# A change to a kernel

A Trainium2 kernel in raw Bass. Each change is traced through the code before it is run; then its result is given, and at the end why.

## The inputs

From the reference program:

~~~python
D_MODEL = 1024
BATCH = 1
SEQ = 2048
DEPTH = 1
CHUNK = 64
N_MIXERS = 3
PLE_DIM = 256
D_FF = 4 * D_MODEL
NORM_EPS = 1e-6
SSM_GROUP = 16
SSM_GROUPS = D_MODEL // SSM_GROUP
SSM_STATE = 64
DT_MIN = 1e-3
DT_MAX = 1e-1
CONV_WIDTH = 3
FOX_HEAD_DIM = 64
FOX_HEADS = D_MODEL // FOX_HEAD_DIM
Q_BLOCK = 128
N_SSM_LAYERS = len(range(0, DEPTH, N_MIXERS))
N_CONV_LAYERS = len(range(1, DEPTH, N_MIXERS))
N_FOX_LAYERS = len(range(2, DEPTH, N_MIXERS))
D_MIX = D_MODEL
EPS = 1e-6
NEG = -1e30
ATT_HEAD_DIM = 64
D_ATT = D_MIX // 4
ATT_HEADS = D_ATT // ATT_HEAD_DIM
ATT_LEFT_CHUNKS = 8
ATT_BAND = (ATT_LEFT_CHUNKS + 1) * CHUNK
MAX_REL = 128
N_REL = 2 * MAX_REL + 1
D_ML = D_MIX // 2
ML_HEADS = 4
ML_HEAD_DIM = D_ML // ML_HEADS
ML_CONV = 4
D_CONV = D_MIX - D_ATT - D_ML
CONV_WIDTH_2 = 31
IN_SIZES = (D_ATT, D_ATT, D_ATT, D_ATT,
            D_ML, D_ML, D_ML, D_ML, D_ML,
            ML_HEADS, ML_HEADS,
            D_CONV, D_CONV, D_CONV)
def setup_inputs(seed=0):
    out = dict(first_inputs(seed))
    for name, value in second_inputs(seed + 1).items():
        if name != "x":
            out[name + "_2"] = value
    return out
def setup_inputs(seed=0):
    import zlib
    import numpy as np
    out = dict(_drawn_inputs(seed))
    spreads = {}
    factors = {'norm_ple': 2.747, 'ssm_lam_re': 8.0, 'ml_b_i_2': 5.173}
    for name, (base, spread) in spreads.items():
        noise = np.random.default_rng([zlib.crc32(name.encode()), seed]).standard_normal(out[name].shape)
        drawn = base * np.exp(spread * noise) if base else spread * noise
        out[name] = __import__('jax').numpy.asarray(drawn.astype(out[name].dtype))
    for name, factor in factors.items():
        out[name] = (out[name] * factor).astype(out[name].dtype)
    return out
~~~

## The kernel

This version passes the check below. Parts that the changes do not touch are left out, as marked.

~~~python
from contextlib import ExitStack
import concourse.bass as bass
from concourse import mybir
ALU = mybir.AluOpType
ACT = mybir.ActivationFunctionType
AX = mybir.AxisListType
F32 = mybir.dt.float32
F32R = mybir.dt.float32r
P = 128
SEQ = 2048
D = 1024
EPS = 1e-6
# ... lines 13 to 17 left out
def tools(nc, ctx):
# ... lines 19 to 23 left out
    def sb(name, shape, dt=F32):
        return ctx.enter_context(nc.sbuf_tensor(name, shape, dt))
    def ps(name, shape):
        return ctx.enter_context(nc.psum_tensor(name, shape, F32))
    def sem(name):
        held.append(nc.alloc_semaphore(name))
        return held[-1]
# ... lines 31 to 33 left out
NP = 32
# ... lines 35 to 38 left out
QS = 2
NS = NP // QS
TB4 = 4
HALF = NP // 2
# ... lines 43 to 49 left out
    sb, ps, sem = tools(nc, ctx)
# ... lines 51 to 408 left out
def s5_states(nc, env, d, ctx):
    sb, ps, sem = tools(nc, ctx)
    U, Win, aT, xs = env["U"], env["Win"], env["aT"], env["xs"]
    SC, SU = 8, NCH // 8
    t1 = sb("s5_t1", [P, 2, NP, SU])
# ... lines 414 to 499 left out
    sb, ps, sem = tools(nc, ctx)
# ... lines 501 to 600 left out
    sb, ps, sem = tools(nc, ctx)
# ... lines 602 to 634 left out
NB = 2
TB = SEQ // NB
KD = D // P
F_GROUPS, F_TILES = 8, 4
N_GLU, N_MLP, N_PLE, N_FM, N_TM = 2 * KD, F_GROUPS * 2 * F_TILES, KD + 2, 20, 14
TILE_MLP = N_GLU
TILE_PLE = TILE_MLP + N_MLP
TILE_FM = TILE_PLE + N_PLE
TILE_TM = TILE_FM + N_FM
N_TILE = TILE_TM + N_TM
JOB_STAT1 = N_GLU
JOB_MLP = JOB_STAT1 + 1
JOB_STAT2 = JOB_MLP + F_GROUPS * (F_TILES + KD)
# ... lines 648 to 651 left out
JOB_TM = JOB_GI + 2
TM_COLS = [256, 512, 512, 512]
# ... lines 654 to 659 stand in the diff
KINDS += ["tm"] * (TM_JOBS[0] + TM_JOBS[1]) + ["tm_sigmoid"] * TM_JOBS[2] + ["tm_silu"] * TM_JOBS[3]
BY_ACT = [k in ("c_b", "silu", "tm_sigmoid", "tm_silu") for k in KINDS]
before = lambda j, by_act: sum(b == by_act for b in BY_ACT[:j])
# ... lines 663 to 680 left out
GAIN_OF = [0, 1, 3]
XADD_OF = [0, KD * F_GROUPS, KD + KD * F_GROUPS]
N_XADD = KD + KD * F_GROUPS + KD
assert N_TILE % 2 == 0 and N_JOB % 4 == 0
def dense(nc, env, d, ctx):
    ctx.callback(env["held"].close)
    sb, ps, sem = tools(nc, ctx)
    ident, eps = env["ident"], env["eps"]
    halves = lambda v: v.rearrange("p (a b) -> p a b", a=2)
    X = sb("X", [P, KD, TB])
    x_at = nc.sbuf_base - KD * TB * 4
    Tt = sb("Tt", [P, KD, TB])
# ... lines 693 to 716 stand in the diff
    c_w, c_b = sb("d_cw", [P, 2, C_TAPS]), sb("d_cb", [P, 2])
    gains = sb("gains", [P, 4, KD])
    gwr = sb("gwr", [P, KD, 8])
    gwh, gwl = sb("gwh", [P, KD, 8], F32R), sb("gwl", [P, KD, 8], F32R)
    GH = [FH[:].rearrange("p a b -> p (a b)").rearrange("p (k n) -> p k n", k=KD), None]
    GL = [FL[:].rearrange("p a b -> p (a b)").rearrange("p (k n) -> p k n", k=KD), None]
# ... lines 723 to 735 stand in the diff
    half = lambda n: slice(n * (TB // 2), (n + 1) * (TB // 2))
    ph_done, pl_done, gh_done, gl_done, ones_set = sem("ph_done"), sem("pl_done"), sem("gh_done"), sem("gl_done"), sem("ones_set")
# ... lines 738 to 741 left out
    with nc.Block() as block:
        @block.sync
        def _(sp):
# ... lines 745 to 748 left out
            def load(w, tile, s, n):
                free, at = (w + 1, tile) if n == 0 else (sp.snap(w + 1), sp.snap(tile, min_val=0, max_val=N_TILE - 1))
# ... lines 751 to 755 left out
            for tb in range(NB):
                tok = tb * TB
                for s in range(2):
                    load(tb * N_TILE + 2 + s, 2 + s, s, 0)
                sp.dma_start(X[:], d["x_feat"][:, :, tok:tok + TB].rearrange("k p n -> p k n")).then_inc(ld_x, 16)
# ... lines 761 to 767 stand in the diff
                        load(tb * N_TILE + 2 * i + s, 2 * i + s, s, 1)
                if tb + 1 < NB:
                    for s in range(2):
                        load(tb * N_TILE + N_TILE + s, s, s, 0)
                    sp.wait_ge(job_done, N_JOB * tb + (JOB_TM + sum(TM_JOBS[:3])))
                    sp.dma_start(YR[:], d["y_hi"][:, :, tok + TB:tok + 2 * TB].rearrange("k p n -> p k n")).then_inc(ld_y, 16)
# ... lines 774 to 777 left out
                sp.wait_ge(job_done, N_JOB * tb + N_JOB)
        @block.scalar
# ... lines 780 to 786 stand in the diff
                act.wait_ge(raw_loaded[s], 16 * w2 + 16)
                act.copy(dst, WR[s][:]).then_inc(hi_done, 1)
            def whi(w2, s):
                hi(w2, s, WH[s][:])
            act.wait_ge(ld_g, 32)
            act.copy(gwh[:], gwr[:]).then_inc(gh_done, 1)
            for s in range(2):
                whi(0, s)
            for tb in range(NB):
                job0, w0 = tb * N_JOB, tb * (N_TILE // 2)
# ... lines 797 to 846 left out
                act.preload_act_table_set("natural_log_exp_and_others")
# ... lines 848 to 867 stand in the diff
                for i in range(2):
                    hi(w0 + (TILE_PLE + 2) // 2, i, FH[:, 2 + i])
                act.wait_ge(ld_p, 16 * tb + 16)
                for k in range(2):
                    act.copy(FH[:, k], Tt[:, k]).then_inc(ph_done, 1)
# ... lines 873 to 888 left out
                def store_rows(i):
                    ks = X_PARTS[i]
# ... lines 891 to 901 left out
                def take(j):
                    src, fn = ps4[slot_of(j)][:], ACT.Sigmoid if KINDS[j] in ("c_b", "tm_sigmoid") else ACT.Silu
# ... lines 904 to 915 left out
                def store(j):
# ... lines 917 to 928 left out
                    elif KINDS[j] == "gi":
                        n = j - GI_AT
                        dst, src = d["gi"][:, tb * TB + n * (TB // 2):tb * TB + (n + 1) * (TB // 2)], v[0:8, 0]
                    else:
                        g, n = group_of(j)
                        per = TB // TM_JOBS[g]
                        dst = d["tm"][tb * TB + n * per:tb * TB + (n + 1) * per, sum(TM_COLS[:g]):sum(TM_COLS[:g + 1])]
                        dst = dst.rearrange("(t p) n -> p t n", p=P)
                        src = flat(v[:]).rearrange("p (t n) -> p t n", n=TM_COLS[g])
# ... lines 938 to 969 left out
        def _(pool):
# ... lines 971 to 976 stand in the diff
                pool.wait_ge(hi_done, w + 1)
                pool.tensor_tensor(dst, raw, src.bitcast(F32), ALU.subtract).then_inc(raw_free, 1)
            def wlo(w, s):
                lo(w, s, WL[s][:], WH[s][:], WR[s][:])
            for s in range(2):
# ... lines 982 to 1002 stand in the diff
                    pool.wait_ge(ph_done, 2 * tb + k + 1)
                    pool.tensor_tensor(FL[:, k], Tt[:, k], FH[:, k].bitcast(F32), ALU.subtract).then_inc(pl_done, 1)
# ... lines 1005 to 1010 stand in the diff
                for i in range(N_TM):
                    g = 0 if i < 2 else (i + 2) // 4
                    c = (i if i < 2 else (i - 2) % 4) * P
                    lo(w0 + (TILE_TM + i), i % 2, GL[g % 2][:, :, c:c + P], GH[g % 2][:, :, c:c + P],
                       WR[i % 2][:].rearrange("p (k n) -> p k n", k=KD))
                if tb + 1 < NB:
                    for s in range(2):
                        wlo(w0 + (N_TILE + s), s)
                    for n in range(2):
                        for k in range(KD):
                            pool.wait_ge(yh_done, 16 * tb + 8 * n + k + 1)
                            pool.tensor_tensor(AL[:, k, half(n)], YR[:, k, half(n)], AH[:, k, half(n)].bitcast(F32),
                                               ALU.subtract).then_inc(yl_done, 1)
        @block.vector
        def _(dve):
# ... lines 1026 to 1032 stand in the diff
            dve.memset(mx_tail[:], 0.0).then_inc(mc, 1)
            dve.sem_inc(conv_out, 1)
# ... lines 1035 to 1037 left out
            dve.tensor_tensor(gains[:, 3], gains[:, 2], gains[:, 3], ALU.mult).then_inc(tails_set, 1)
            dve.wait_ge(tails_set, 2)
            for tb in range(NB):
                job0 = tb * N_JOB
                def mix(job, base, m, s):
# ... lines 1043 to 1049 left out
                    xm = X[:, bass.ds(m, 1), :].rearrange("p o (a n) -> p (o a) n", a=2)
# ... lines 1051 to 1056 left out
                def add_up(n, acc):
                    dve.wait_ge(sq_done, 32 * tb + (n + 1))
                    first = n % 8 == 0 if n < 16 else n < 18
                    if first:
                        dve.tensor_copy(acc, square_at(n)).then_inc(acc_done, 1)
                    else:
                        dve.wait_ge(acc_done, 32 * tb + n)
                        dve.tensor_tensor(acc, acc, square_at(n), ALU.add).then_inc(acc_done, 1)
                def lo_part(i, k):
# ... lines 1066 to 1071 stand in the diff
                def last_norms():
                    dve.wait_ge(r_done, 4 * tb + 3)
                    dve.wait_ge(acc_done, 32 * tb + 32)
                    dve.tensor_tensor(V[0][:], R1, R1, ALU.mult).then_inc(rr_done, 1)
                    dve.wait_ge(rr_done, 2 * tb + 1)
                    dve.wait_ge(job_done, job0 + (JOB_STAT3 + 2))
# ... lines 1078 to 1094 left out
                for k in range(KD - 2):
                    lo_part(0, k)
                for k in range(KD - 2, KD):
                    add_up(k, halves(RB[:]))
# ... lines 1099 to 1137 stand in the diff
                def convolve(j, i):
                    x, out, m0 = MX[:, i % 2], V[j % 2], MC_INC * 8 * tb + MC_INC * i + 1
                    tail = slice(TB, TB + M_TAPS - 1)
                    dve.wait_ge(mc, m0)
                    dve.wait_ge(conv_out, 8 * tb + (i + 1))
                    dve.tensor_tensor(halves(x[:, M_TAPS - 1:]), ps4[slot_of(j)][:], halves(RB[:]), ALU.mult).then_inc(copied, 1)
# ... lines 1144 to 1146 left out
                    for k in range(M_TAPS):
                        xk = halves(x[:, k:k + TB])
                        dve.wait_ge(mc, m0 + (k + 1))
                        if k == 0:
                            step = dve.tensor_scalar(out[:], xk, m_w[:, i, 0:1], m_b[:, i:i + 1], ALU.mult, ALU.add)
                        else:
                            step = dve.scalar_tensor_tensor(out[:], xk, m_w[:, i, k:k + 1], out[:], ALU.mult, ALU.add)
                        step.then_inc(conv_out if k == M_TAPS - 1 else mc, 1)
                    dve.tensor_copy(mx_tail[:, i], x[:, tail]).then_inc(mc, 1)
                def add_tap(n):
                    k, t = n // 2, n % 2
                    xk = CU[:, t, k:k + TB]
                    if k == 0:
                        dve.wait_ge(cu_done, CU_INC * tb + 3 * t + 3)
                        step = dve.tensor_scalar(CV[:, t], xk, c_w[:, t, 0:1], c_b[:, t:t + 1], ALU.mult, ALU.add)
                    else:
                        dve.wait_ge(tap, N_TAP * tb + (n - 1))
                        step = dve.scalar_tensor_tensor(CV[:, t], xk, c_w[:, t, k:k + 1], CV[:, t], ALU.mult, ALU.add)
                    step.then_inc(tap, 1)
                taps = 0
                for j in range(N_COPY):
                    if not BY_ACT[j]:
                        dve.wait_ge(job_done, job0 + (JOB_FM + j + 1))
                    src = ps4[slot_of(j)]
# ... lines 1171 to 1217 left out
        def _(pe):
# ... lines 1219 to 1228 left out
            def two_by_parts(jobs, k_tiles, ah, al, wait, between=None):
                for ks in (range(k_tiles - 1), (k_tiles - 1,)):
                    for q, (slot, wh, wl) in enumerate(jobs):
                        for n, t in enumerate(halves_of):
                            for k in ks:
                                if n == 0 and q == 0:
                                    wait(k)
                                for i, (l, r) in enumerate(((wh(k), ah[:, k, t]), (wh(k), al[:, k, t]), (wl(k), ah[:, k, t]))):
                                    last = pe.matmul(ps4[slot][:, n], l, r, start=(k == 0 and i == 0),
                                                     stop=(k == k_tiles - 1 and i == 2))
                        if k_tiles - 1 in ks:
                            last.then_inc(job_done, 1)
                    if between and k_tiles - 1 not in ks:
                        between()
# ... lines 1243 to 1260 left out
            def job(slot, k_tiles, wh, wl, ah, al):
                for n in range(2):
                    last = product(ps4[slot][:, n], k_tiles, lambda k: three(wh, wl, ah, al, k, half(n)))
                last.then_inc(job_done, 1)
            def tile(s, at=0):
                return (lambda k: WH[s][:, (at + k) * P:(at + k + 1) * P]), (lambda k: WL[s][:, (at + k) * P:(at + k + 1) * P])
            def stat(slot, count, acc=RB[:]):
                pe.wait_ge(acc_done, count)
# ... lines 1269 to 1274 stand in the diff
                pe.wait_ge(copied, N_BY_DVE * tb + 4)
                pe.wait_ge(gated, N_BY_ACT * tb + 1)
                for n in range(2):
                    for j in range(2):
                        if n == 0:
                            pe.wait_ge(raw_free, w0 + (j + 3))
# ... lines 1281 to 1289 left out
                with pe.Fori(1, N_GLU // 4) as b:
                    for j in range(4):
                        pe.wait_ge(raw_free, w0 + 4 * b + (j + 3))
                        pe.wait_ge(mix_done if j % 2 else sg_done, 16 * tb + 2 * b + (j // 2 + 1))
                        job(j, KD, *tile(j % 2), AH, AL)
# ... lines 1295 to 1300 stand in the diff
                        two_by_passes([((JOB_MLP + f) % 4, *tile(f % 2), lambda f=f: pe.wait_ge(raw_free, w1 + (3 + f)))
                                       for f in range(2)], KD, AH, AL,
                                      lambda k: pe.wait_ge(ah_done, 24 * tb + (k + 1)),
                                      lambda k: pe.wait_ge(al_done, 24 * tb + (k + 1)),
# ... lines 1305 to 1326 stand in the diff
                gate01 = [((JOB_PLE + 2 * m) % 4, *tile(m)) for m in range(2)]
                def gate_part(m, ks):
                    slot, wh, wl = gate01[m]
                    for n, t in enumerate(halves_of):
# ... lines 1331 to 1406 left out
A_HEADS, A_DIM = 4, 64
A_TILES = A_HEADS * A_DIM // P
QB = 128
N_QB = SEQ // QB
WIN = 512 + QB
# ... lines 1412 to 1429 left out
    sb, ps, sem = tools(nc, ctx)
    ident, eps, rows = env["ident"], env["eps"], env["rows"]
    env["weights"] = ExitStack()
    env["wh"] = wh = nc.alloc_sbuf_tensor_at("o_wh", [P, KD, D], F32R, offset=nc.sbuf_top)
    env["wl"] = wl = env["weights"].enter_context(nc.sbuf_tensor("o_wl", [P, KD, D], F32R, side="right"))
# ... lines 1435 to 1458 left out
    sq_done, ms_done, ln_done, r_done, qk_done, spare_free = (
        sem(f"at_{n}") for n in ("sq_done", "ms_done", "ln_done", "r_done", "qk_done", "spare_free"))
    corner_done = sem("at_corner_done")
    s_done, b_done, n_done, e_done, t_done, p_done, pv_done, rc_done, zr_done, m_done, may_add = (
        sem(f"at_{n}") for n in ("s_done", "b_done", "n_done", "e_done", "t_done", "p_done", "pv_done", "rc_done", "zr_done",
                                 "m_done", "may_add"))
# ... lines 1465 to 1576 left out
            def copy(u, g):
                act.wait_ge(t_done, 2 * u + g + 1)
                if u >= 2:
                    act.wait_ge(pv_done, u - 1)
                nb = n_keys(u)
                act.copy(pT[:, u % 2, g, 0:nb], t_ps[:, 0:nb * QB].rearrange("p (t n) -> p t n", n=QB)).then_inc(p_done, 1)
# ... lines 1583 to 1751 left out
MC = 128
N_MC = SEQ // MC
M_SCALE = float(P) ** -0.5
M_W = M_HEADS * P
CW = P + 1
LG = 2
N_MIXED = KD
N_AM = KD - C_TILES
OT = P
# ... lines 1761 to 1763 left out
        sb, ps, sem = tools(nc, ctx)
# ... lines 1765 to 1770 left out
        self.ld, self.a_done, self.v_done, self.st, self.turned, self.tok_done = (
            sem(f"m_{n}") for n in ("ld_gates", "a_done", "v_done", "st_rows", "turned", "tok_done"))
# ... lines 1773 to 1788 left out
        a_done, v_done = self.a_done, self.v_done
# ... lines 1790 to 1799 left out
        n, v_done = [0], self.v_done
# ... lines 1801 to 1855 left out
def mlstm_chunks(nc, env, d, ctx):
# ... lines 1857 to 1861 left out
    sb, ps, sem = tools(nc, ctx)
    ident, eps, rows = env["ident"], env["eps"], env["rows"]
    H, R = M_HEADS, rows.n
# ... lines 1865 to 1868 left out
    ks = sb("m_ks", [P, 2, H, LG * MC])
# ... lines 1870 to 1896 left out
    cols = lambda c: slice(c % LG * MC, (c % LG + 1) * MC)
    landed = lambda c: 16 * (c // (2 * LG) + 1)
    names = ("e w wcp qp dm s kt sd kw num upd c neg den rec h hm sq rn r h2 h3 x om").split()
    S = {n: sem(f"m_{n}_done") for n in names}
    (e_done, w_done, wcp_done, qp_done, dm_done, s_done, kt_done, sd_done, kw_done, num_done, upd_done, c_done,
     neg_done, den_done, rec_done, h_done, hm_done, sq_done, rn_done, r_done, h2_done, h3_done, x_done, om_done) = S.values()
# ... lines 1903 to 2130 left out
    sb, ps, sem = tools(nc, ctx)
    ident, wh, wl = env["ident"], env["wh"], env["wl"]
# ... lines 2133 to 2228 left out
def tiles(w, cols, k_tiles=None):
# ... lines 2230 to 2243 left out
    glu, w1, w2 = a["ssm_w_glu"][0], a["mlp_w1"][0], a["mlp_w2"][0]
# ... lines 2245 to 2249 left out
    for fg in range(F_GROUPS):
# ... lines 2251 to 2318 left out
~~~

## The check

Each version is built for the chip and then run in the instruction-level simulator with its race detector on. The run must end, and the outputs must be finite and agree with the reference within bounds. A version can fail by a data race, a semaphore race, a deadlock, NaN or inf, wrong values, a read of memory that it has not written, or a refusal by the build. The simulator fills memory that was never written with NaN and refuses most reads of bytes that still belong to an earlier tile.

## Change 1, to the kernel above

~~~diff
--- before.py
+++ after.py
@@ -654,6 +654,12 @@
 TM_JOBS = [2, 4, 4, 4]
 N_JOB = JOB_TM + sum(TM_JOBS)
 N_COPY = N_JOB - JOB_FM
+N_OPS, WB = 14, 2 * P
+OP1 = {"T1": 0, "B11": 1}
+OP2 = {"T2": 0, "T4": 1, "T3": 2, "B21": 3, "B22": 4}
+F_OPS, F_SQ, F_T = 9, 5, 8
+RIGHT = {1: ("W11", "B11"), 2: ("W12", "B21"), 3: ("S4", "B22"), 4: ("W22", "T4"), 5: ("S1", "T1"), 6: ("S2", "T2"), 7: ("S3", "T3")}
+W_MAIN, W_SUM = {"W11": 0, "W12": 1, "S3": 2, "W22": 3}, {"S1": 0, "S2": 1, "S4": 2}
 C_B, C_A, C_Z, A_Z, M_QK, A_QK = (slice(*v) for v in ((0, 2), (2, 4), (4, 6), (6, 8), (8, 16), (16, 20)))
 GI_AT, TM_AT = N_FM, N_FM + 2
 KINDS = ["c_b"] * 2 + ["c_a"] * 2 + ["silu"] * 4 + ["conv"] * 8 + ["copy"] * 4 + ["gi"] * 2
@@ -693,24 +699,36 @@
     t_at = nc.sbuf_base - KD * TB * 4
     AH, AL = env["AHL"][:, 0], env["AHL"][:, 1]
     FH, FL = sb("FH", [P, F_TILES, TB], F32R), sb("FL", [P, F_TILES, TB], F32R)
+    f_end = nc.sbuf_base
     YR = nc.alloc_sbuf_tensor_at("YR", [P, KD, TB], F32, offset=nc.sbuf_base - 2 * F_TILES * TB * 4)
     SQ0 = nc.alloc_sbuf_tensor_at("SQ0", [P, 2, TB], F32, offset=nc.sbuf_base - 2 * F_TILES * TB * 4)
+    sb("w_pad", [P, WB])
+    OPS_H = nc.alloc_sbuf_tensor_at("OPS_H", [P, N_OPS, TB // 2], F32R, offset=t_at)
+    OPS_L = nc.alloc_sbuf_tensor_at("OPS_L", [P, N_OPS, TB // 2], F32R, offset=t_at + N_OPS * TB * 2)
+    we_at = t_at + 2 * N_OPS * TB * 2
+    WE = nc.alloc_sbuf_tensor_at("WE", [P, 3 * WB], F32, offset=we_at)
+    WEH = nc.alloc_sbuf_tensor_at("WEH", [P, 3 * WB], F32R, offset=we_at + 3 * WB * 4)
+    WEL = nc.alloc_sbuf_tensor_at("WEL", [P, 3 * WB], F32R, offset=we_at + 6 * WB * 4)
+    assert we_at + 9 * WB * 4 == f_end + WB * 4
     WR = [sb(f"WR{i}", [P, TB]) for i in range(2)]
     WH = [sb(f"WH{i}", [P, TB], F32R) for i in range(2)]
     WL = [sb(f"WL{i}", [P, TB], F32R) for i in range(2)]
-    SG = [sb(f"SG{i}", [P, 2, TB // 2]) for i in range(2)]
-    V = [sb(f"V{i}", [P, 2, TB // 2]) for i in range(2)]
+    VS = sb("VS", [P, 4 * TB])
+    TV = [VS[:, TB + i * (TB + TB // 2):TB + (i + 1) * (TB + TB // 2)] for i in range(2)]
+    V = [halves(TV[i][:, TB // 2:]) for i in range(2)]
+    SG = [halves(VS[:, 0:TB]), VS[:, TB:4 * TB].rearrange("p (a b) -> p a b", a=2)[:, :, 0:TB // 2]]
     RB = sb("RB", [P, TB])
     ones = sb("ones_d", [P, P])
     cv_n, cu_n = 2 * TB * 4, -(-2 * (C_TAPS - 1 + TB) * 4 // 32) * 32
     CU = nc.alloc_sbuf_tensor_at("CU", [P, 2, C_TAPS - 1 + TB], F32, offset=x_at)
     CV = nc.alloc_sbuf_tensor_at("CV", [P, 2, TB], F32, offset=x_at + cu_n)
     MX = nc.alloc_sbuf_tensor_at("MX", [P, 2, M_TAPS - 1 + TB], F32, offset=x_at + cv_n + cu_n)
+    gained_at = lambda k: Tt[:, 4 + k % 2]
     R1 = halves(Tt[:, 0])
     X_PARTS = (slice(0, 3), slice(3, KD))
     assert cu_n <= 3 * TB * 4
     RB1, RB2 = Tt[:, KD - 2], Tt[:, KD - 1]
-    square_at = lambda n: halves(SQ0[:, n % 2]) if n < 8 else V[n % 2][:] if n < 16 else halves(Tt[:, 2 + n % 2])
+    square_at = lambda n: halves(SQ0[:, n % 2]) if n < 8 else (SG[0], V[1])[n % 2] if n < 16 else halves(Tt[:, 2 + n % 2])
     ple = lambda F, m: (lambda k: F[:, 2 + m // 4, (2 * (m % 4) + k) * P:(2 * (m % 4) + k + 1) * P])
     cu_tail, mx_tail = sb("cu_tail", [P, 2, C_TAPS - 1]), sb("mx_tail", [P, 8, M_TAPS - 1])
     m_w, m_b = sb("d_mw", [P, 8, M_TAPS]), sb("d_mb", [P, 8])
@@ -723,13 +741,22 @@
     GH[1] = nc.alloc_sbuf_tensor_at("TH", [P, KD, 512], F32R, offset=t_at)[:]
     GL[1] = nc.alloc_sbuf_tensor_at("TL", [P, KD, 512], F32R, offset=t_at + KD * 512 * 4)[:]
     ps4 = [ps(f"ps_job{i}", [P, 2, TB // 2]) for i in range(4)]
-    print("DENSE", nc.sbuf_base, nc.sbuf_top)
     raw_loaded = [sem("raw_loaded0"), sem("raw_loaded1")]
     hi_done, raw_free = sem("w_hi_done"), sem("w_raw_free")
     job_done, sg_done, mix_done, xadd = sem("job_done"), sem("sg_done"), sem("mix_done"), sem("x_added")
     sq_done, acc_done, ln_done, r_done = sem("sq_done"), sem("acc_done"), sem("ln_done"), sem("r_done")
-    ah_done, al_done, xfin = sem("ah_done"), sem("al_done"), sem("x_final")
+    t_done, ah_done, al_done, xfin = sem("t_done"), sem("ah_done"), sem("al_done"), sem("x_final")
     relu_done, v_done, fh_done, fl_done = sem("relu_done"), sem("v_done"), sem("fh_done"), sem("fl_done")
+    tt_done, ws_done, weh_done, wel_done = sem("tt_done"), sem("ws_done"), sem("weh_done"), sem("wel_done")
+    p_done = {p: sem(f"p{p}_done") for p in (1, 2, 3, 5, 6, 7)}
+    p_read = {p: sem(f"p{p}_read") for p in (1, 2, 3, 5, 6, 7)}
+    x1_done, xu_done, u3_done, own_done = (sem(n) for n in ("x1_done", "xu_done", "u3_done", "own_done"))
+    C1, U2, U3 = (TV[0][:, i * (TB // 2):(i + 1) * (TB // 2)] for i in range(3))
+    def op_at(name, i):
+        return 2 * i + OP1[name] if name in OP1 else 4 + 5 * i + OP2[name]
+    def bank(p, q):
+        slot, n = {1: (1 + q % 2, 0), 5: (1, 1), 6: (3, 0), 3: (3, 1), 2: (2, 1), 7: (0, 0), 4: (0, 1)}[p]
+        return ps4[slot][:, n]
     ld_x, ld_y, ld_p, ld_g = sem("ld_x"), sem("ld_y"), sem("ld_p"), sem("ld_gains")
     yh_done, yl_done, scaled, rs_done = sem("yh_done"), sem("yl_done"), sem("scaled"), sem("rs_done")
     rsT = sb("rsT", [P, TB // P])
@@ -761,7 +788,7 @@
                 with sp.Fori(2, TILE_PLE // 2 + 1) as i:
                     for s in range(2):
                         load(tb * N_TILE + 2 * i + s, 2 * i + s, s, 1)
-                sp.wait_ge(al_done, 24 * tb + 10)
+                sp.wait_ge(job_done, N_JOB * tb + JOB_STAT2)
                 sp.dma_start(Tt[:, 0:2], d["p_feat"][:, :, tok:tok + TB].rearrange("k p n -> p k n")).then_inc(ld_p, 16)
                 with sp.Fori(TILE_PLE // 2 + 1, N_TILE // 2) as i:
                     for s in range(2):
@@ -780,7 +807,6 @@
         def _(act):
             act.sem_inc(sg_done, 2)
             act.sem_inc(gated, 1)
-            act.sem_inc(fh_done, 2)
             for s in range(2):
                 act.sem_inc(st_out[s], 16)
             def hi(w2, s, dst):
@@ -848,20 +874,75 @@
                 inverse_rms(JOB_STAT1, 1, halves(RB[:]))
                 def group(fg, last):
                     w1 = w0 + fg * F_TILES + TILE_MLP // 2
-                    for f in range(F_TILES):
-                        n = 32 * tb + 4 * fg + f
-                        act.wait_ge(job_done, job0 + fg * (F_TILES + KD) + (JOB_MLP + f + 1))
-                        whi(w1 + (f // 2 + 1), f % 2)
-                        act.wait_ge(relu_done, n + 1)
-                        act.activation(halves(FH[:, f]), SG[f % 2][:], ACT.Square).then_inc(fh_done, 1)
-                    if last:
-                        act.wait_ge(fl_done, 32 * tb + (4 * F_GROUPS + 2))
-                    for m2 in range(F_TILES):
-                        act.wait_ge(job_done, job0 + fg * (F_TILES + KD) + (JOB_MLP + F_TILES + 2 * m2 + 2))
-                        whi(w1 + (F_TILES + m2) // 2 + 1, m2 % 2)
-                        for k in (2 * m2, 2 * m2 + 1) if last else ():
+                    g = fg + F_GROUPS * tb
+                    jobs = job0 + fg * (F_TILES + KD)
+                    def hi_op(i, name, src):
+                        act.copy(OPS_H[:, op_at(name, i)], src).then_inc(fh_done, 1)
+                    def hi_main(q):
+                        act.wait_ge(ws_done, 16 * g + 4 * (q + 1))
+                        whi(w1 + (F_TILES + q) // 2, q % 2)
+                    def hi_sums(q):
+                        act.wait_ge(ws_done, 16 * g + 4 * (q + 1))
+                        act.wait_ge(p_done[3], 4 * g + q + 1)
+                        act.copy(WEH[:], WE[:]).then_inc(weh_done, 1)
+                    def first_product(q):
+                        act.wait_ge(p_done[1], 4 * g + q + 1)
+                        if q == 0:
+                            act.wait_ge(fl_done, F_OPS * g + (2 + 4))
+                        else:
+                            act.wait_ge(p_read[6], 4 * g + q)
+                            if q > 1:
+                                act.wait_ge(x1_done, 3 * g + q - 1)
+                        act.copy(C1, bank(1, q)).then_inc(p_read[1], 1)
+                    def squared(q):
+                        for k in (2 * q, 2 * q + 1) if last else ():
                             squares(8 + k, k, KD * F_GROUPS + k + 1)
                             hi_part(1, k)
+                    for f in range(2):
+                        act.wait_ge(job_done, jobs + (JOB_MLP + f + 1))
+                        whi(w1 + 1, f)
+                        act.wait_ge(tt_done, F_T * g + f + 1)
+                        act.copy(OPS_H[:, 2 * f:2 * f + 2].rearrange("p a b -> p (a b)"), TV[f][:, 0:TB]).then_inc(fh_done, 1)
+                    act.wait_ge(job_done, jobs + (JOB_MLP + 3))
+                    hi_main(0)
+                    hi_sums(0)
+                    act.wait_ge(v_done, F_SQ * g + 3)
+                    act.copy(OPS_H[:, 7:9], SG[0][:]).then_inc(fh_done, 1)
+                    act.wait_ge(tt_done, F_T * g + 5)
+                    act.copy(OPS_H[:, 4:7].rearrange("p a b -> p (a b)"), TV[0]).then_inc(fh_done, 1)
+                    act.wait_ge(job_done, jobs + (JOB_MLP + 4))
+                    hi_main(1)
+                    act.wait_ge(tt_done, F_T * g + 6)
+                    hi_op(1, "T2", TV[1][:, 0:TB // 2])
+                    act.wait_ge(v_done, F_SQ * g + 4)
+                    hi_op(1, "B22", SG[0][:, 1])
+                    first_product(0)
+                    act.wait_ge(tt_done, F_T * g + 7)
+                    hi_op(1, "T3", V[1][:, 1])
+                    act.wait_ge(v_done, F_SQ * g + 5)
+                    hi_op(1, "B21", SG[0][:, 0])
+                    act.wait_ge(tt_done, F_T * g + 8)
+                    hi_op(1, "T4", V[1][:, 0])
+                    first_product(1)
+                    hi_sums(1)
+                    act.wait_ge(job_done, jobs + (JOB_MLP + F_TILES + 2))
+                    hi_main(2)
+                    if last:
+                        act.wait_ge(fl_done, 2 + F_OPS * F_GROUPS * (tb + 1))
+                    squared(0)
+                    hi_sums(2)
+                    act.wait_ge(job_done, jobs + (JOB_MLP + F_TILES + 4))
+                    hi_main(3)
+                    first_product(2)
+                    squared(1)
+                    hi_sums(3)
+                    act.wait_ge(job_done, jobs + (JOB_MLP + F_TILES + 6))
+                    whi(w1 + F_TILES, 0)
+                    first_product(3)
+                    squared(2)
+                    act.wait_ge(job_done, jobs + (JOB_MLP + F_TILES + 8))
+                    whi(w1 + F_TILES, 1)
+                    squared(3)
                 with act.Fori(0, F_GROUPS - 1) as fg:
                     group(fg, False)
                 group(F_GROUPS - 1, True)
@@ -971,6 +1052,7 @@
             pool.memset(ones[:], 1.0 / D).then_inc(ones_set, 1)
             pool.sem_inc(raw_free, 2)
             pool.sem_inc(fl_done, 2)
+            pool.sem_inc(wel_done, 1)
             pool.wait_ge(gh_done, 1)
             pool.tensor_tensor(gwl[:], gwr[:], gwh[:].bitcast(F32), ALU.subtract).then_inc(gl_done, 1)
             def lo(w, s, dst, src, raw):
@@ -982,21 +1064,63 @@
                 wlo(s, s)
             for tb in range(NB):
                 w0 = tb * N_TILE
+                def lo_part(k):
+                    pool.wait_ge(ah_done, 24 * tb + (16 + k + 1))
+                    pool.wait_ge(t_done, 8 * tb + (k + 1))
+                    pool.tensor_tensor(AL[:, k], gained_at(k), AH[:, k].bitcast(F32), ALU.subtract).then_inc(al_done, 1)
                 with pool.Fori(0, N_GLU // 2) as b:
                     for s in range(2):
                         wlo(w0 + 2 * b + (s + 2), s)
-                def group(fg, last):
+                def group(fg):
                     w1 = w0 + fg * (2 * F_TILES) + TILE_MLP
-                    for f in range(F_TILES):
-                        wlo(w1 + (f + 2), f % 2)
-                        pool.wait_ge(fh_done, 32 * tb + 4 * fg + (f + 3))
-                        pool.wait_ge(v_done, 32 * tb + 4 * fg + (f + 3))
-                        pool.tensor_tensor(halves(FL[:, f]), V[f % 2][:], halves(FH[:, f]).bitcast(F32), ALU.subtract).then_inc(fl_done, 1)
-                    for m2 in range(F_TILES):
-                        wlo(w1 + (F_TILES + m2 + 2), m2 % 2)
-                with pool.Fori(0, F_GROUPS - 1) as fg:
-                    group(fg, False)
-                group(F_GROUPS - 1, True)
+                    g = fg + F_GROUPS * tb
+                    def lo_ops(n, at, src):
+                        pool.wait_ge(fh_done, F_OPS * g + n)
+                        pool.tensor_tensor(OPS_L[:, at], src, OPS_H[:, at].bitcast(F32), ALU.subtract).then_inc(fl_done, 1)
+                    def lo_op(n, name, src):
+                        lo_ops(n, op_at(name, 1), src)
+                    def lo_sums(q):
+                        pool.wait_ge(weh_done, 4 * g + q + 1)
+                        pool.tensor_tensor(WEL[:], WE[:], WEH[:].bitcast(F32), ALU.subtract).then_inc(wel_done, 1)
+                    rows = lambda v: v.rearrange("p (a b) -> p a b", b=TB // 2)
+                    for f in range(2):
+                        wlo(w1 + (f + 2), f)
+                        lo_ops(f + 1, slice(2 * f, 2 * f + 2), rows(TV[f][:, 0:TB]))
+                    wlo(w1 + F_TILES, 0)
+                    lo_sums(0)
+                    lo_ops(3, slice(7, 9), SG[0][:])
+                    lo_ops(4, slice(4, 7), rows(TV[0]))
+                    wlo(w1 + (F_TILES + 1), 1)
+                    lo_op(5, "T2", TV[1][:, 0:TB // 2])
+                    lo_op(6, "B22", SG[0][:, 1])
+                    lo_op(7, "T3", V[1][:, 1])
+                    lo_op(8, "B21", SG[0][:, 0])
+                    lo_op(9, "T4", V[1][:, 0])
+                    def add_c1(q):
+                        pool.wait_ge(p_read[1], 4 * g + q + 1)
+                        pool.wait_ge(xadd, N_XADD * tb + KD * fg + (KD + 2))
+                        xm = X[:, 2 * q, half(0)]
+                        pool.tensor_tensor(xm, xm, C1, ALU.add).then_inc(x1_done, 1)
+                    def add_u2(q):
+                        pool.wait_ge(p_read[6], 4 * g + q + 1)
+                        pool.wait_ge(p_read[5], 4 * g + q + 1)
+                        xm = X[:, 2 * q, half(1)]
+                        pool.tensor_tensor(xm, xm, U2, ALU.add).then_inc(xu_done, 1)
+                    lo_sums(1)
+                    add_c1(1)
+                    wlo(w1 + (F_TILES + 2), 0)
+                    add_u2(1)
+                    lo_sums(2)
+                    add_c1(2)
+                    wlo(w1 + (F_TILES + 3), 1)
+                    add_u2(2)
+                    lo_sums(3)
+                    wlo(w1 + 2 * F_TILES, 0)
+                    add_c1(3)
+                    add_u2(3)
+                    wlo(w1 + (2 * F_TILES + 1), 1)
+                with pool.Fori(0, F_GROUPS) as fg:
+                    group(fg)
                 for i in range(2):
                     lo(w0 + (TILE_PLE + 2 + i), i, FL[:, 2 + i], FH[:, 2 + i], WR[i][:])
                 for k in range(2):
@@ -1005,6 +1129,8 @@
                 with pool.Fori(0, KD // 2) as b:
                     for s in range(2):
                         wlo(w0 + 2 * b + (TILE_PLE + 4 + s), s)
+                for k in range(KD):
+                    lo_part(k)
                 with pool.Fori(0, N_FM // 2 - 1) as b:
                     for s in range(2):
                         wlo(w0 + 2 * b + (TILE_FM + s + 2), s)
@@ -1026,7 +1152,6 @@
             dve.memset(V[0][:, 0, 0:1], 0.0).then_inc(mix_done, 2)
             dve.memset(V[0][:, 0, 1:2], 0.0).then_inc(xadd, 2)
             dve.sem_inc(gsc_done, 2)
-            dve.sem_inc(v_done, 2)
             dve.memset(V[0][:, 0, 3:4], 0.0).then_inc(copied, 4)
             dve.wait_ge(copied, 4)
             dve.memset(cu_tail[:], 0.0).then_inc(tails_set, 1)
@@ -1066,6 +1191,11 @@
                     dve.wait_ge(ah_done, 24 * tb + (8 * i + k + 1))
                     dve.scalar_tensor_tensor(AL[:, k], X[:, k], gains[:, GAIN_OF[i], k:k + 1], AH[:, k].bitcast(F32),
                                              ALU.mult, ALU.subtract).then_inc(al_done, 1)
+                def gained(k):
+                    dve.wait_ge(xadd, N_XADD * tb + (2 + XADD_OF[2] + k + 1))
+                    if k >= 2:
+                        dve.wait_ge(al_done, 24 * tb + (16 + k - 1))
+                    dve.tensor_scalar(gained_at(k), X[:, k], gains[:, GAIN_OF[2], k:k + 1], None, ALU.mult).then_inc(t_done, 1)
                 def last_sums(k):
                     for n, acc in ((16 + 2 * k, RB1), (17 + 2 * k, RB2)):
                         add_up(n, halves(acc))
@@ -1099,39 +1229,168 @@
                 for k in range(KD - 2, KD):
                     lo_part(0, k)
                 def group(fg, last):
-                    for f in range(F_TILES):
-                        n = 32 * tb + 4 * fg + f
-                        dve.wait_ge(r_done, 4 * tb + 1)
-                        dve.wait_ge(job_done, job0 + fg * (F_TILES + KD) + (JOB_MLP + f + 1))
-                        dve.wait_ge(fh_done, n + 1)
-                        dve.wait_ge(v_done, n + 1)
-                        dve.scalar_tensor_tensor(SG[f % 2][:], ps4[(JOB_MLP + f) % 4][:], 0.0, halves(RB[:]),
+                    g = fg + F_GROUPS * tb
+                    jobs = job0 + fg * (F_TILES + KD)
+                    w1 = tb * (N_TILE // 2) + fg * F_TILES + TILE_MLP // 2
+                    n1, n2 = (slice(i, i + 1) for i in range(2))
+                    def relu_square(f, dst, ns, n):
+                        dve.wait_ge(job_done, jobs + (JOB_MLP + f + 1))
+                        dve.scalar_tensor_tensor(dst[:, ns], ps4[(JOB_MLP + f) % 4][:, ns], 0.0, halves(RB[:])[:, ns],
                                                  ALU.max, ALU.mult).then_inc(relu_done, 1)
-                        dve.wait_ge(relu_done, n + 1)
-                        dve.wait_ge(fl_done, n + 1)
-                        dve.tensor_tensor(V[f % 2][:], SG[f % 2][:], SG[f % 2][:], ALU.mult).then_inc(v_done, 1)
+                        dve.wait_ge(relu_done, F_SQ * g + n)
+                        dve.tensor_tensor(dst[:, ns], dst[:, ns], dst[:, ns], ALU.mult).then_inc(v_done, 1)
+                        dve.wait_ge(v_done, F_SQ * g + n)
+                    def second_t2(i):
+                        dve.wait_ge(fl_done, F_OPS * g + (2 + i + 1))
+                        t1 = TV[i][:, 0:TB // 2]
+                        dve.tensor_tensor(t1, SG[0][:, 1], t1, ALU.subtract).then_inc(tt_done, 1)
+                    def second_t3(i):
+                        dve.tensor_tensor(V[i][:, 1], SG[0][:, 1], V[i][:, 1], ALU.subtract).then_inc(tt_done, 1)
+                    def second_t4(i):
+                        dve.wait_ge(tt_done, F_T * g + 3 + 3 * i)
+                        dve.tensor_tensor(V[i][:, 0], SG[0][:, 0], TV[i][:, 0:TB // 2], ALU.subtract).then_inc(tt_done, 1)
+                    def weight_sums(q):
+                        w, n = WR[q % 2], 16 * g + 4 * q
+                        part = lambda i: slice(i * WB, (i + 1) * WB)
+                        dve.wait_ge(raw_loaded[q % 2], 16 * (w1 + (F_TILES + q) // 2) + 16)
+                        dve.wait_ge(wel_done, 4 * g + q + 1)
+                        dve.tensor_tensor(WE[:, part(0)], w[:, part(2)], w[:, part(3)], ALU.add).then_inc(ws_done, 1)
+                        dve.wait_ge(ws_done, n + 1)
+                        dve.tensor_tensor(WE[:, part(1)], WE[:, part(0)], w[:, part(0)], ALU.subtract).then_inc(ws_done, 1)
+                        dve.tensor_tensor(w[:, part(2)], w[:, part(0)], w[:, part(2)], ALU.subtract).then_inc(ws_done, 1)
+                        dve.wait_ge(ws_done, n + 2)
+                        dve.tensor_tensor(WE[:, part(2)], w[:, part(1)], WE[:, part(1)], ALU.subtract).then_inc(ws_done, 1)
+                    def x_half(q, m, n):
+                        return X[:, 2 * q + m, half(n)]
+                    def done(p, q):
+                        dve.wait_ge(p_done[p], 4 * g + q + (2 if p == 3 else 1))
+                    def fifth(q):
+                        done(5, q)
+                        for m in range(2):
+                            xm = x_half(q, m, 1)
+                            step = dve.tensor_tensor(xm, xm, bank(5, q), ALU.add)
+                        step.then_inc(p_read[5], 1)
+                    def sixth(q):
+                        done(6, q)
+                        dve.wait_ge(p_read[1], 4 * g + q + 1)
+                        if q > 1:
+                            dve.wait_ge(xu_done, 3 * g + q - 1)
+                        dve.tensor_tensor(U2, C1, bank(6, q), ALU.add).then_inc(p_read[6], 1)
+                    def seventh(q):
+                        done(7, q)
+                        dve.wait_ge(p_read[6], 4 * g + q + 1)
+                        dve.tensor_tensor(U3, U2, bank(7, q), ALU.add).then_inc(p_read[7], 1)
+                        dve.wait_ge(p_read[7], 4 * g + q + 1)
+                        dve.wait_ge(p_read[5], 4 * g + q + 1)
+                        xm = x_half(q, 1, 1)
+                        dve.tensor_tensor(xm, xm, U3, ALU.add)
+                        xm = x_half(q, 1, 0)
+                        dve.tensor_tensor(xm, xm, U3, ALU.add).then_inc(u3_done, 1)
+                    def own_adds():
+                        dve.wait_ge(p_read[5], 4 * g + 1)
+                        dve.wait_ge(p_read[6], 4 * g + 1)
+                        for v, n in ((C1, 0), (U2, 1)):
+                            xm = x_half(0, 0, n)
+                            step = dve.tensor_tensor(xm, xm, v, ALU.add)
+                        step.then_inc(own_done, 1)
+                    def third(q):
+                        done(3, q)
+                        if q:
+                            dve.wait_ge(xu_done, 3 * g + q)
+                        else:
+                            dve.wait_ge(own_done, g + 1)
+                        xm = x_half(q, 0, 1)
+                        dve.tensor_tensor(xm, xm, bank(3, q), ALU.add).then_inc(p_read[3], 1)
+                    def second(q):
+                        done(2, q)
+                        if q:
+                            dve.wait_ge(x1_done, 3 * g + q)
+                        xm = x_half(q, 0, 0)
+                        dve.tensor_tensor(xm, xm, bank(2, q), ALU.add).then_inc(p_read[2], 1)
+                    def fourth(q):
+                        dve.wait_ge(job_done, jobs + (JOB_MLP + F_TILES + 2 * q + 2))
+                        dve.wait_ge(u3_done, 4 * g + q + 1)
+                        xm = x_half(q, 1, 0)
+                        dve.tensor_tensor(xm, xm, bank(4, q), ALU.add).then_inc(xadd, 2)
+                    def sums(q, i):
+                        if last:
+                            add_up(8 + 2 * q + i, halves(RB[:]))
+                    def lows(k):
+                        if last:
+                            lo_part(1, k)
+                    dve.wait_ge(r_done, 4 * tb + 1)
+                    dve.wait_ge(fl_done, F_OPS * g + 2)
+                    for f in range(2):
+                        relu_square(f, V[f], slice(0, 2), f + 1)
+                        dve.tensor_tensor(TV[f][:, 0:TB // 2], V[f][:, 1], V[f][:, 0], ALU.subtract).then_inc(tt_done, 1)
+                    weight_sums(0)
+                    relu_square(2, SG[0], slice(0, 2), 3)
+                    second_t2(0)
+                    second_t3(0)
+                    second_t4(0)
+                    weight_sums(1)
+                    dve.wait_ge(fl_done, F_OPS * g + (2 + 3))
+                    relu_square(3, SG[0], n2, 4)
+                    second_t2(1)
+                    second_t3(1)
+                    relu_square(3, SG[0], n1, 5)
+                    fifth(0)
+                    second_t4(1)
                     if last:
                         dve.wait_ge(al_done, 24 * tb + 8)
-                    for m in range(KD):
-                        dve.wait_ge(job_done, job0 + fg * (F_TILES + KD) + (JOB_MLP + F_TILES + m + 1))
-                        xm = halves(X[:, m])
-                        dve.tensor_tensor(xm, xm, ps4[(JOB_MLP + F_TILES + m) % 4][:], ALU.add).then_inc(xadd, 1)
-                        if last:
-                            add_up(8 + m, halves(RB[:]))
-                            lo_part(1, m)
+                    sixth(0)
+                    own_adds()
+                    seventh(0)
+                    third(0)
+                    second(0)
+                    fourth(0)
+                    fifth(1)
+                    weight_sums(2)
+                    sixth(1)
+                    sums(0, 0)
+                    seventh(1)
+                    third(1)
+                    second(1)
+                    sums(0, 1)
+                    fourth(1)
+                    fifth(2)
+                    weight_sums(3)
+                    sixth(2)
+                    sums(1, 0)
+                    seventh(2)
+                    third(2)
+                    second(2)
+                    sums(1, 1)
+                    fourth(2)
+                    fifth(3)
+                    sixth(3)
+                    sums(2, 0)
+                    seventh(3)
+                    third(3)
+                    second(3)
+                    sums(2, 1)
+                    fourth(3)
+                    for k in range(KD - 2):
+                        lows(k)
+                    sums(3, 0)
+                    sums(3, 1)
+                    lows(KD - 2)
+                    lows(KD - 1)
                 with dve.Fori(0, F_GROUPS - 1) as fg:
                     group(fg, False)
                 group(F_GROUPS - 1, True)
                 for m in range(KD):
+                    if m == KD - 1:
+                        for k in range(2):
+                            gained(k)
                     scale_gate(m)
                     if m and m < KD - 1:
                         last_sums(m - 1)
                     mix(JOB_PLE, KD, m, m % 2)
-                for k in range(KD - 1):
-                    lo_part(2, k)
                 for k in (KD - 2, KD - 1):
                     last_sums(k)
-                lo_part(2, KD - 1)
+                for k in range(2, KD):
+                    gained(k)
                 last_norms()
                 def slot_free(j):
                     dve.wait_ge(st_out[j % 2], 16 * N_STORE * tb + 16 * ((j - FIRST_V) // 2 + 1))
@@ -1269,6 +1528,7 @@
                 for n in range(2):
                     last = pe.matmul(ps4[slot][:, n], ones[:], acc[:, n * (TB // 2):(n + 1) * (TB // 2)], start=True, stop=True)
                 last.then_inc(job_done, 1)
+            pe.sem_inc(p_done[3], 1)
             pe.wait_ge(ones_set, 1)
             for tb in range(NB):
                 w0 = tb * N_TILE
@@ -1295,6 +1555,60 @@
                 def group(fg, first):
                     w1 = w0 + fg * (2 * F_TILES) + TILE_MLP
                     x1 = N_XADD * tb + KD * fg
+                    g = fg + F_GROUPS * tb
+                    def product_of(p, q, ks=(0, 1)):
+                        w, b = RIGHT[p]
+                        s, at = (q % 2, W_MAIN[w]) if w in W_MAIN else (None, W_SUM[w])
+                        wh, wl = (WEH, WEL) if s is None else (WH[s], WL[s])
+                        for i in ks:
+                            cols, op = slice((2 * at + i) * P, (2 * at + i + 1) * P), op_at(b, i)
+                            for n, (l, r) in enumerate(((wh, OPS_H), (wh, OPS_L), (wl, OPS_H))):
+                                last = pe.matmul(bank(p, q), l[:, cols], r[:, op], start=(i == 0 and n == 0), stop=(i == 1 and n == 2))
+                        if 1 in ks:
+                            last.then_inc(job_done, 2) if p == 4 else last.then_inc(p_done[p], 1)
+                    def operands(n):
+                        if n:
+                            pe.wait_ge(fl_done, F_OPS * g + (2 + n))
+                    def product1(q):
+                        pe.wait_ge(raw_free, w1 + (F_TILES + q + 3))
+                        if q == 0:
+                            pe.wait_ge(relu_done, F_SQ * g + 3)
+                            operands(2)
+                        elif q > 1:
+                            pe.wait_ge(p_read[1], 4 * g + q - 1)
+                        product_of(1, q)
+                    def product5(q):
+                        pe.wait_ge(wel_done, 4 * g + q + 2)
+                        if q:
+                            pe.wait_ge(p_read[5], 4 * g + q)
+                        product_of(5, q)
+                    def product2(q, ks=(0, 1), n=0):
+                        operands(n)
+                        if q:
+                            pe.wait_ge(p_read[2], 4 * g + q)
+                        product_of(2, q, ks)
+                    def product6(q, ks=(0, 1), n=0):
+                        operands(n)
+                        if q:
+                            pe.wait_ge(p_read[6], 4 * g + q)
+                        product_of(6, q, ks)
+                    def product3(q, n=0):
+                        operands(n)
+                        if q:
+                            pe.wait_ge(p_read[3], 4 * g + q)
+                        product_of(3, q)
+                    def product7(q, n=0):
+                        operands(n)
+                        if q:
+                            pe.wait_ge(p_read[7], 4 * g + q)
+                        else:
+                            pe.wait_ge(relu_done, F_SQ * g + 5)
+                        product_of(7, q)
+                    def product4(q, n=0):
+                        operands(n)
+                        if q:
+                            pe.wait_ge(xadd, x1 + (KD + 2 + 2 * q))
+                        product_of(4, q)
                     if first:
                         pe.wait_ge(mix_done, 16 * tb + (KD - 1 + 2))
                         pe.wait_ge(sg_done, 16 * tb + (KD + 2))
@@ -1305,22 +1619,36 @@
                                       lambda: stat(JOB_STAT1 % 4, 32 * tb + 8))
                     for f in range(2 if first else 0, F_TILES):
                         pe.wait_ge(raw_free, w1 + (f + 3))
-                        pe.wait_ge(xadd, x1 + (f + 5 + 2))
+                        pe.wait_ge(xadd, x1 + ((6 if f == 0 else KD) + 2))
+                        if f == 0:
+                            pe.wait_ge(p_read[5], 4 * g)
                         if (JOB_MLP + f) % 4 == JOB_STAT1 % 4:
                             pe.wait_ge(r_done, 4 * tb + 1)
                         job((JOB_MLP + f) % 4, KD, *tile(f % 2), AH, AL)
-                    pe.wait_ge(raw_free, w1 + (F_TILES + 3))
-                    pe.wait_ge(relu_done, 32 * tb + 4 * fg + 2)
-                    two_by_parts([((JOB_MLP + F_TILES + m) % 4, *tile(0, m * F_TILES)) for m in range(2)], F_TILES, FH, FL,
-                                 lambda k: pe.wait_ge(fl_done, 32 * tb + 4 * fg + (k + 1 + 2)))
-                    for m in range(2, KD):
-                        if m % 2 == 0:
-                            pe.wait_ge(raw_free, w1 + (F_TILES + m // 2 + 3))
-                        if m < 4:
-                            pe.wait_ge(relu_done, 32 * tb + 4 * fg + (m + 1))
-                        else:
-                            pe.wait_ge(xadd, x1 + (KD + m - 3 + 2))
-                        job((JOB_MLP + F_TILES + m) % 4, F_TILES, *tile(m // 2 % 2, m % 2 * F_TILES), FH, FL)
+                    product1(0)
+                    product5(0)
+                    product2(0, (0,), 3)
+                    product6(0, (0,), 4)
+                    product1(1)
+                    product6(0, (1,), 5)
+                    product3(0, 6)
+                    product7(0, 7)
+                    product2(0, (1,), 8)
+                    product4(0, 9)
+                    product2(1)
+                    product5(1)
+                    product6(1)
+                    product3(1)
+                    product7(1)
+                    product4(1)
+                    for q in (2, 3):
+                        product1(q)
+                        product5(q)
+                        product6(q)
+                        product3(q)
+                        product7(q)
+                        product2(q)
+                        product4(q)
                 group(0, True)
                 with pe.Fori(1, F_GROUPS) as fg:
                     group(fg, False)
~~~

### Trace

1. The diff in order.
 - Constants name 14 operand blocks, 5 squares and 9 operand copies per group, and the seven products of a Winograd-form 2x2 product.
 - Buffers: OPS_H/OPS_L/WE/WEH/WEL laid over Tt, FH, FL and w_pad; SG and V become views of VS; TV, C1, U2, U3 are views; `square_at` and `gained_at` change.
 - New semaphores: t_done, tt_done, ws_done, weh_done, wel_done, p_done[p], p_read[p], x1_done, xu_done, u3_done, own_done. `bank` maps products to half-slots of ps4.
 - sp: the p_feat load now waits on `job_done`.
 - act: `group` makes the high parts and copies product 1 into C1.
 - pool: low parts, plus adds of C1 and U2 into X; the third norm's low part moves here.
 - dve: squares, sums and adds into X; `gained`.
 - pe: the seven products per q; one initial `pe.sem_inc(p_done[3], 1)`.

2. Layout. Tt is 8*1024*4 = 32768 bytes, and FH plus FL another 32768, so 65536. OPS_H and OPS_L take 2*14*512*4 = 57344, and the three weight buffers 9*256*4 = 9216. The sum is 66560 = 65536 + 1024, and w_pad is 1024, so the assert holds. VS is 16 KiB, as the four old tiles were. Net growth is 1 KiB.

3. Views. TV[0] is VS columns 1024:2560, and V[0] its last 1024 columns. SG[1] is columns 1024:1536 and 2560:3072, the heads of TV[0] and TV[1], so disjoint from V. C1 = TV[0][0:512], U2 = TV[0][512:1024], U3 = TV[0][1024:1536].

4. Algebra. T1 = B12-B11, T2 = B22-T1, T3 = B22-B12, T4 = B21-T2. S1 = W21+W22, S2 = S1-W11, S3 = W11-W21, S4 = W12-S2. The sign of T4 is flipped, and `fourth` adds instead of subtracting, which agrees. Slots: i=0 gives 4:7 = T2,T4,T3, the order of TV[0] after T4; 7:9 = B21,B22, the order of SG[0]. Values agree.

5. Counts. Per group tt_done rises 8 (two T1, then T2,T3,T4 for each i), with `second_t4` waiting on 3 and 6. fl_done rises 9, relu_done and v_done 5, ws_done 16, x1_done and xu_done 3, and xadd 4*2 = 8 = KD. p_done[3] starts at 1, so `done` with +2 on p=3 is right, and `hi_sums(0)` at g=0 needs 1, which is present. wel_done starts at 1: `weight_sums(0)` needs 1 and `product5(0)` needs 2. No cycle appears in these.

6. PSUM. JOB_MLP = 17, so jobs f=0..3 use slots 1,2,3,0. Products 1 and 5 at q=0 use slot 1, with product 1 waiting on relu_done 5g+3, which covers f=0,1,2 and slots 1,2,3. Products 7 and 4 use slot 0, after relu_done 5g+5. In the next group, f=0 waits on xadd x1+8 and p_read[5] 4g, and the others on xadd x1+10, the last `fourth`. Closed by those waits.

7. U2's life. Does `sixth(q)` overwrite U2 while Pool reads it? For q=2 it waits xu_done 3g+1, which is `add_u2(1)`; for q=3, 3g+2. For q=1 the earlier readers are on DVE itself (`own_adds`, `seventh(0)`), and DVE's wait in `seventh(0)` on p_read[7] 4g+1 covers both. U2 across groups: `third(3)` waits xu_done 3g+3 before DVE goes on to the next group's V[0]. Closed.

8. C1's life. Its writer is ACT: `act.copy(C1, bank(1, q)).then_inc(p_read[1], 1)`. At q=0 the wait is fl_done 9g+6, so Pool's `lo_ops(4, ...)` has read TV[0], and ACT's earlier wait tt_done 8g+5 covers DVE's T4 read. At q=2 and 3 it waits `p_read[6]` at 4g+q and `x1_done` at 3g+q-1, which are `add_c1(1)` and `add_c1(2)`. Those hold for the Pool reader.

9. At q=1, who reads C1 of q=0? Two DVE instructions: `dve.tensor_tensor(U2, C1, bank(6, q), ALU.add).then_inc(p_read[6], 1)` in `sixth(0)`, and afterwards the first trip of `own_adds`, `for v, n in ((C1, 0), (U2, 1))`, which adds C1 into X[:, 0, half 0]. Pool has no `add_c1(0)`. The question is whether `first_product(1)` waits for the second reader.

10. With g=0, q=1 its waits are p_done[1] >= 2 and p_read[6] >= 1; the `if q > 1` clause is skipped. p_read[6] reaches 1 when `sixth(0)` ends, before `own_adds` has read anything. own_done is awaited only in `third(0)`, on DVE. p_done[1] = 2 comes from `product1(1)`, which PE issues before the second half of product 6(0) and which waits on raw_free only, so it carries nothing from `own_adds`.

11. Could an earlier ACT wait cover it? Just before it stand tt_done 8g+8 (`second_t4(1)`, ahead of `sixth(0)` in DVE order) and v_done 5g+5, also earlier. Neither reaches `own_adds`. ACT copies 512 columns into C1 once p_read[6] is 1, and the same increment releases `own_adds`, whose other wait, p_read[5] >= 1, was met by `fifth(0)`. The read and the overwrite begin together, on two engines that the Trainium skill's overview says are unsynchronized. Nothing orders them in any group.

12. Remaining X accesses. `own_adds` ends in own_done, which `third(0)` awaits, and `second(0)` comes after on DVE. `fourth` waits u3_done. Pool's add for q>=1 comes before `second` and `third` through x1_done and xu_done. WEH reuse is held by p_done[3], and SG[0] reuse by fl_done 9g+5. These close.

13. Forecast weighing: no certain build refusal or cycle shows in the printed lines. The C1 pair, ACT writing in `first_product(1)` against DVE reading in `own_adds`, is unordered on every schedule from group 0 on, and it is expected to be reported as a data race before any comparison of values.

Verdict before the run: it fails with a data race (chance of passing: 6 in 100).

### Result

The version failed with a data race.

~~~text
RaceCondition: Single-core race (core 0)
WRITE(VS) without proper synchronization with prior op READ(VS) which is DVE instruction #434, but this WRITE is only synchronized with DVE instructions through #433.
Prior Instruction I-5270 : DVE TensorTensor wait:S[p6_read]>=R[DVE_tmp_5185] out=[dt.float32@X_set:[[8192, 128], [1, 512]]] in=[dt.float32@X_set:[[8192, 128], [1, 512]], dt.float32@VS_set+1024:[[4096, 128], [1, 512]]] op=AluOpType.add 
Current Instruction I-3211 : ACT TensorCopy wait:S[p6_read]>=R[Activation_tmp_3158] out=[dt.float32@VS_set+1024:[[4096, 128], [1, 512]]] in=[dt.float32@ps_job2_set:[[1024, 128], [1, 512]]]  update:S[p1_read]++1
~~~

## Trying a fix

Steps 9 to 11 found this fault. ACT I-3211 is `first_product(1)` writing C1 (VS+1024); DVE I-5270, instruction #434, is `own_adds` reading it. The `p6_read` wait covers only through #433, `sixth(0)`. ACT must also await `own_done` at q=1; later passes have `x1_done`.

~~~diff
--- before.py
+++ after.py
@@ -894,4 +894,6 @@
                             if q > 1:
                                 act.wait_ge(x1_done, 3 * g + q - 1)
+                            else:
+                                act.wait_ge(own_done, g + 1)
                         act.copy(C1, bank(1, q)).then_inc(p_read[1], 1)
                     def squared(q):
~~~

`own_done` rises once per group, on the second add of `own_adds`, after #434, so g + 1 covers the C1 read. No cycle appears: `own_adds` needs only `fifth(0)` and `sixth(0)`, whose inputs precede ACT's new wait. The other C1, U2, weight and PSUM reuses checked in the printed lines are ordered. The remaining risk is a later fault, hidden by this one, in the reused Tt, SG or V regions, where left-out lines matter. Chance of passing: 80 in 100.

The patched version passed the check.

The pass confirms that the added `own_done` wait cures the race under the simulator; the patched version was not run on a chip. The wait makes `p_read[6]` redundant at q=1. It also holds ACT's copy until the U2 add of `own_adds` is finished, although only the C1 add needs that, so this one overlap is given up. Change 1 is otherwise kept.

## Why change 1 failed

An overwrite on another engine must come after the last read of the old value. A count that an earlier reader increments covers only the instructions up to that reader. Before the change there was no C1: DVE added the product from PSUM straight into X, so no ACT copy could overtake a read.

A chip can be harmed too: the Trainium skill's overview says the engines run in parallel and that unsynchronized access to one memory is a real hazard. X could then receive q=1's product in place of q=0's.

The trace in hindsight. The forecast was right, and steps 9 to 11 decided it: the second reader of C1, the skipped `if q > 1` clause and the search of earlier ACT waits. Recounted and holding: 57344 + 9216 = 66560 bytes in step 2; tt_done 8 and fl_done 9 per group in step 5; slots 1, 2, 3, 0 in step 6; x1_done 3g+1 and 3g+2 in step 8. The pass of the patched version, which differs only in `first_product`, settles for the simulator the layout, deadlock and U2 questions of steps 2, 5 and 7, and the X accesses of step 12. The fault that the try's forecast feared behind this one did not appear.

To carry over. When one buffer is reused, list every reader of each trip's value, a reader that only one trip has included (here `own_adds`). Then check that the next writer on another engine is ordered after all of them, directly or through other waits. A wait on an earlier reader's count alone does not cover a later reader.
